# A change to a kernel

A Trainium2 kernel in Tile. Each change is traced through the code before it is run; then its result is given, and at the end why.

## The inputs

From the reference program:

~~~python
D_MODEL = 2048
BATCH = 1
SEQ = 256
DEPTH = 1
CHUNK = 64
Q_BLOCK = 128
FOX_HEADS = 8
FOX_HEAD_DIM = 128
FOX_WIDTH = FOX_HEADS * FOX_HEAD_DIM
CONV_WIDTH = 1024
CONV_K = 3
N_BRANCHES = 2
PLE_DIM = 256
N_GROUPS = 4
EXPERTS_PER_GROUP = 8
N_EXPERTS = N_GROUPS * EXPERTS_PER_GROUP
TOP_K_IN_GROUP = 2
EXPERT_FF = 512
NORM_EPS = 1e-6
IN_COLS = 3 * FOX_WIDTH + FOX_HEADS + 3 * CONV_WIDTH + N_BRANCHES * D_MODEL
kernel_name = "hybrid_fox_shortconv_hiermoe_block"
_drawn_inputs = setup_inputs
def setup_inputs(seed: int = 0) -> dict:
    key = jax.random.key(seed)
    ks = jax.random.split(key, 20)
    f32 = jnp.float32
    D, L = D_MODEL, DEPTH
    nrm = lambda k, shape, fan_in: jax.random.normal(k, shape, f32) * (fan_in ** -0.5)
    gain = lambda k, shape: 1.0 + 0.01 * jax.random.normal(k, shape, f32)
    return {
        "x": jax.random.normal(ks[0], (BATCH, SEQ, D), f32),
        "p": jax.random.normal(ks[1], (DEPTH, BATCH, SEQ, PLE_DIM), f32),
        "g_mix": gain(ks[2], (L, D)),
        "w_in": nrm(ks[3], (L, D, IN_COLS), D),
        "b_f": jax.random.uniform(ks[4], (L, FOX_HEADS), f32, 1.0, 4.0),
        "conv_w": nrm(ks[5], (L, CONV_K, CONV_WIDTH), CONV_K),
        "w_branch_a": nrm(ks[6], (L, FOX_WIDTH, D), FOX_WIDTH),
        "w_branch_b": nrm(ks[7], (L, CONV_WIDTH, D), CONV_WIDTH),
        "w_out": nrm(ks[8], (L, D, D), D),
        "g_ffn": gain(ks[9], (L, D)),
        "w_router_group": nrm(ks[10], (L, D, N_GROUPS), D),
        "b_router_group": 0.01 * jax.random.normal(ks[11], (L, N_GROUPS), f32),
        "w_router_expert": nrm(ks[12], (L, D, N_EXPERTS), D),
        "b_router_expert": 0.01 * jax.random.normal(ks[13], (L, N_EXPERTS), f32),
        "w_gate_up": nrm(ks[14], (L, N_EXPERTS, D, 2 * EXPERT_FF), D),
        "w_down": nrm(ks[15], (L, N_EXPERTS, EXPERT_FF, D), EXPERT_FF),
        "g_ple": gain(ks[16], (L, D)),
        "w_ple_gate": nrm(ks[17], (L, D, D), D),
        "w_ple_proj": nrm(ks[18], (L, PLE_DIM, D), PLE_DIM),
        "g_final": gain(ks[19], (D,)),
    }
def setup_inputs(seed=0):
    import zlib
    import numpy as np
    out = dict(_drawn_inputs(seed))
    spreads = {}
    factors = {'g_mix': 3.024,
     'g_ffn': 4.388,
     'b_router_group': 6.888,
     'b_router_expert': 8.0,
     'g_ple': 8.0,
     'g_final': 5.838}
    for name, (base, spread) in spreads.items():
        noise = np.random.default_rng([zlib.crc32(name.encode()), seed]).standard_normal(out[name].shape)
        drawn = base * np.exp(spread * noise) if base else spread * noise
        out[name] = __import__('jax').numpy.asarray(drawn.astype(out[name].dtype))
    for name, factor in factors.items():
        out[name] = (out[name] * factor).astype(out[name].dtype)
    return out
~~~

## The kernel

This version passes the check below. Parts that the changes do not touch are left out, as marked.

~~~python
from contextlib import ExitStack
import concourse.bass as bass
import concourse.tile as tile
from concourse import mybir
from concourse._compat import with_exitstack
F32 = mybir.dt.float32
FR = mybir.dt.float32r
BF = mybir.dt.bfloat16
I32 = mybir.dt.int32
U32 = mybir.dt.uint32
AF = mybir.ActivationFunctionType
OP = mybir.AluOpType
AX = mybir.AxisListType
P = 128
T = 256
NT = 2
D = 2048
KD = D // P
H = 8
FW = 1024
CW = 1024
NG = 4
EPG = 8
NE = 32
FF = 512
PD = 256
CAP = 32
EPS = 1e-6
BIG = 1024.0
NEG = -1.0e30
LOOK = 3
@with_exitstack
def block_kernel(
    ctx: ExitStack,
    tc: tile.TileContext,
    x, p, g_mix, w_in, b_f, conv_w, w_branch_a, w_branch_b, w_out, g_ffn,
    w_router_group, b_router_group, w_router_expert, b_router_expert,
    w_gate_up, w_down, g_ple, w_ple_gate, w_ple_proj, g_final, out,
):
    nc = tc.nc
    V, S, G, PE, SY = nc.vector, nc.scalar, nc.gpsimd, nc.tensor, nc.sync
    const = ctx.enter_context(tc.tile_pool(name="const", bufs=1))
    small = ctx.enter_context(tc.tile_pool(name="small", bufs=2))
    blocks = ctx.enter_context(tc.tile_pool(name="blocks", bufs=1))
    ev = ctx.enter_context(tc.tile_pool(name="ev", bufs=2))
    psum = ctx.enter_context(tc.tile_pool(name="psum", bufs=4, space=bass.MemoryType.PSUM))
    ctx.enter_context(tc.manual_schedule())
    uid = [0]
    def nm(s):
        uid[0] += 1
        return f"{s}_{uid[0]}"
    def acc():
        return psum.tile([P, 512], F32, name=nm("acc"), tag="acc")
    def tmp():
        return psum.tile([P, 512], F32, name=nm("tmp"), tag="tmp")
    def blk(b, shape, dt=F32):
        return blocks.tile(shape, dt, name=nm(f"b{b}"), tag=f"b{b}")
    xs = [blk(21 + t, [P, D]) for t in range(NT)]
    xr = x.rearrange("o (t p) d -> p (o t) d", p=P)
    def load_x(c):
        for t in range(NT):
            SY.dma_start(out=xs[t][:, c * 512:(c + 1) * 512], in_=xr[:, t, c * 512:(c + 1) * 512])
    load_x(0)
    jp = const.tile([P, P], I32, name="jp")
    G.iota(jp, pattern=[[1, P]], base=0, channel_multiplier=-1)
    ident = const.tile([P, P], F32, name="ident")
    V.tensor_scalar(ident, jp, 0.0, None, op0=OP.is_equal)
    gp = const.tile([72, P], F32, name="gp")
    S.dma_start(out=gp[0:16, :], in_=g_mix.rearrange("o (c p) -> (o c) p", p=P))
    S.dma_start(out=gp[16:32, :], in_=g_ffn.rearrange("o (c p) -> (o c) p", p=P))
    S.dma_start(out=gp[32:48, :], in_=g_ple.rearrange("o (c p) -> (o c) p", p=P))
    S.dma_start(out=gp[48:72, :], in_=conv_w.rearrange("o j (c p) -> (o j c) p", p=P))
    bfb = const.tile([P, H], F32, name="bfb")
    rb = const.tile([P, NG + NE], F32, name="rb")
    wr = const.tile([P, KD, NG + NE], F32, name="wr")
    pTt = const.tile([P, 2, T], F32, name="pTt")
    gps = tmp()
    PE.transpose(gps[:, 0:72], gp, ident[0:72, 0:72])
    gc = const.tile([P, 72], F32, name="gc")
    V.tensor_copy(gc, gps[:, 0:72])
    tri = const.tile([P, P], F32, name="tri")
    V.tensor_scalar(tri, jp, 0.0, None, op0=OP.is_ge)
    ones = const.tile([P, P], F32, name="ones")
    V.memset(ones, 1.0)
    ntri = const.tile([P, T], F32, name="ntri")
    V.tensor_scalar(ntri[:, 0:P], jp, 0.0, -1.0, op0=OP.is_ge, op1=OP.mult)
    V.memset(ntri[:, P:T], -1.0)
    mask = const.tile([P, P], F32, name="mask")
    V.tensor_scalar(mask, jp, 0.0, NEG, op0=OP.is_gt, op1=OP.mult)
    strib = const.tile([P, P], BF, name="strib")
    V.tensor_scalar(strib, jp, 0.0, None, op0=OP.is_gt)
    onesb = const.tile([P, P], BF, name="onesb")
    V.memset(onesb, 1.0)
    iof = const.tile([P, NE], F32, name="iof")
    G.iota(iof, pattern=[[1, NE]], base=0, channel_multiplier=0, allow_small_or_imprecise_dtypes=True)
    iob = const.tile([P, CAP], F32, name="iob")
    V.tensor_scalar(iob, iof[:, 0:CAP], -BIG, None, op0=OP.add)
    LG = const.tile([P, NT, 8], F32, name="LG")
    V.memset(LG, NEG)
    def rms(dst, parts):
        n = parts.shape[-1]
        ms = small.tile([P, NT], F32, name=nm("ms"), tag="ms")
        V.reduce_sum(ms, parts, axis=AX.X)
        V.tensor_scalar(ms, ms, 1.0 / D, EPS, op0=OP.mult, op1=OP.add)
        sq = small.tile([P, NT], F32, name=nm("sq"), tag="sq")
        S.activation(sq, ms, AF.Sqrt)
        V.reciprocal(dst, sq)
        t1 = small.tile([P, NT], F32, name=nm("t1"), tag="t1")
        V.tensor_mul(t1, dst, dst)
        V.tensor_mul(t1, t1, ms)
        V.tensor_scalar(t1, t1, -0.5, 1.5, op0=OP.mult, op1=OP.add)
        V.tensor_mul(dst, dst, t1)
    def split(h, l, src, scale=None):
        if scale is None:
            S.activation(h, src, AF.Copy)
            V.tensor_sub(l, src, h.bitcast(F32))
        else:
            S.activation(h, src, AF.Copy, scale=scale)
            V.scalar_tensor_tensor(l, src, scale, h.bitcast(F32), op0=OP.mult, op1=OP.subtract)
    fillers = []
    def pump(n=1):
        while n > 0 and fillers:
            try:
                next(fillers[0])
                n -= 1
            except StopIteration:
                fillers.pop(0)
    def drain():
        while fillers:
            pump()
    def rotate(lst):
        lst.append(lst.pop(0))
        return lst[-1]
    EARLY = [2, 3, 8, 9, 10, 11, 12, 13]
    free = EARLY + [18, 19, 20, 14, 15, 16, 17, 6, 7, 0, 1]
    def rot_blk(shape):
        return blk(rotate(free), shape)
    def retire(*bs):
        for b in bs:
            free.remove(b)
    class Experts:
        def __init__(self, alloc):
            self.alloc = alloc
            self.q = []
            self.n = 0
        def load_to(self, n):
            while self.n < min(n, 12 * NE):
                e, c = divmod(self.n, 12)
                if c < 8:
                    wt = self.alloc([P, 2, 2 * FF])
                    SY.dma_start(out=wt, in_=w_gate_up[0, e, 2 * c * P:(2 * c + 2) * P, :].rearrange(
                        "(k p) n -> p k n", p=P))
                else:
                    wt = self.alloc([P, D])
                    SY.dma_start(out=wt, in_=w_down[0, e, (c - 8) * P:(c - 7) * P, :])
                self.q.append(wt)
                self.n += 1
        def get(self, n):
            self.load_to(n + 1)
            return self.q.pop(0)
    ex1 = Experts(rot_blk)
    class Gemm:
        def __init__(self, spool, load):
            self.sp = spool
            self.load = load
            self.halves = []
            self.ns = 0
            self.nl = 0
            self.i = 0
            self.cur = {}
        def add(self, src, col, n, ks, acts, evac, before=None):
            cell = {}
            for k in range(0, ks, 2):
                self.halves.append((src, col, n, ks, k, acts, evac, before, cell))
        def load_to(self, j):
            while self.nl < min(j, len(self.halves)):
                src, col, n, ks, k, acts, evac, before, cell = self.halves[self.nl]
                if k % 4 == 0:
                    w = self.load([P, 4, n])
                    SY.dma_start(out=w, in_=src[0, k * P:(k + 4) * P, col:col + n].rearrange(
                        "(k p) n -> p k n", p=P))
                    cell[k] = w
                self.nl += 1
        def split_to(self, j):
            self.load_to(j)
            while self.ns < min(j, len(self.halves)):
                src, col, n, ks, k, acts, evac, before, cell = self.halves[self.ns]
                w = cell[k - k % 4]
                sb = self.sp([P, 2, 2, n])
                split(sb[:, 0], sb[:, 1], w[:, k % 4:k % 4 + 2, :])
                self.cur[self.ns] = sb
                self.ns += 1
        def run(self, upto=None, per=1):
            end = len(self.halves) if upto is None else upto
            while self.i < end:
                i = self.i
                src, col, n, ks, k, acts, evac, before, cell = self.halves[i]
                self.split_to(i + 1)
                if k == 0:
                    if before:
                        before()
                    cell["ps"] = [acc() for _ in range(NT)]
                self.split_to(i + 1 + LOOK)
                sb = self.cur.pop(i)
                for kk in range(2):
                    for t in range(NT):
                        ah, al = acts(k + kk, t)
                        o = cell["ps"][t][:, 0:n]
                        PE.matmul(o, ah, sb[:, 0, kk, :], start=(k + kk == 0), stop=False)
                        PE.matmul(o, ah, sb[:, 1, kk, :], start=False, stop=False)
                        PE.matmul(o, al, sb[:, 0, kk, :], start=False, stop=(k + kk == ks - 1))
                if k + 2 == ks:
                    evac(cell["ps"])
                self.i += 1
                if ks == KD and src is w_out and self.i % 3 == 0:
                    ex1.load_to(min(ex1.n + 1, len(EARLY)))
                pump(per)
    def pairs(h, l):
        return lambda k, t: (h[:, k, t * P:(t + 1) * P], l[:, k, t * P:(t + 1) * P])
    HT_H, HT_L = (0, 1), (2, 3)
    MG = ((4, 5), (6, 7))
    RING = [18, 19, 20]
    SPLIT = [14, 15, 16, 17]
    def ring(shape):
        return blk(rotate(RING), shape)
    def sblk(shape):
        return blk(rotate(SPLIT), shape, FR)
    r1 = const.tile([P, NT], F32, name="r1")
    rq = const.tile([P, NT], F32, name="rq")
    r2 = const.tile([P, NT], F32, name="r2")
    ss1 = const.tile([P, NT, 4], F32, name="ss1")
    ss2 = const.tile([P, NT, 4], F32, name="ss2")
    rps = None
    if True:
        hTh = [blk(b, [P, 8, T], FR) for b in HT_H]
        hTl = [blk(b, [P, 8, T], FR) for b in HT_L]
        def hact(k, t):
            sl = slice(t * P, (t + 1) * P)
            return hTh[k // 8][:, k % 8, sl], hTl[k // 8][:, k % 8, sl]
        g = Gemm(sblk, ring)
        def make_h(c4):
            for c in range(4 * c4, 4 * c4 + 4, 2):
                pv = tmp().rearrange("p (c t) -> p c t", c=2)
                for cc in range(2):
                    for t in range(NT):
                        PE.transpose(pv[:, cc, t * P:(t + 1) * P], xs[t][:, (c + cc) * P:(c + cc + 1) * P], ident)
                for cc in range(2):
                    split(hTh[c // 8][:, c % 8 + cc, :], hTl[c // 8][:, c % 8 + cc, :], pv[:, cc, :], gc[:, c + cc:c + cc + 1])
        qT = blk(4, [P, H, T])
        kT = blk(5, [P, H, T])
        vs = blk(6, [P, NT, FW])
        fs = small.tile([P, NT, H], F32, name="fs", tag="fs", bufs=1)
        ath = blk(8, [P, H, T], FR)
        atl = blk(9, [P, H, T], FR)
        bmh = blk(10, [P, H, T], FR)
        bml = blk(11, [P, H, T], FR)
        def norm1():
            for t in range(NT):
                for c in range(4):
                    jk = ev.tile([P, 512], F32, name=nm("jk"), tag="lg")
                    S.activation(jk, xs[t][:, c * 512:(c + 1) * 512], AF.Square, accum_out=ss1[:, t, c:c + 1])
                    if c % 2:
                        yield
            rms(r1, ss1)
            V.tensor_scalar(rq, r1, float(P) ** -0.5, None, op0=OP.mult)
            yield
        def late_loads():
            G.dma_start(out=bfb, in_=b_f.broadcast_to([P, H]))
            G.dma_start(out=rb[:, 0:NG], in_=b_router_group.broadcast_to([P, NG]))
            G.dma_start(out=rb[:, NG:], in_=b_router_expert.broadcast_to([P, NE]))
            G.dma_start(out=wr[:, :, 0:NG], in_=w_router_group.rearrange("o (k p) c -> p (o k) c", p=P))
            G.dma_start(out=wr[:, :, NG:], in_=w_router_expert.rearrange("o (k p) c -> p (o k) c", p=P))
            G.dma_start(out=psb, in_=p.rearrange("l o (t p) c -> p (l o t) c", p=P))
            yield
            for t in range(NT):
                pt = tmp()
                for c in range(2):
                    PE.transpose(pt[:, c * P:(c + 1) * P], psb[:, t, c * P:(c + 1) * P], ident)
                V.tensor_copy(pTt[:, :, t * P:(t + 1) * P], pt[:, 0:2 * P].rearrange("p (c t) -> p c t", c=2))
                yield
        psb = blk(13, [P, NT, PD])
        fillers.append(norm1())
        fillers.append(late_loads())
        def scaled(dst, ps, r, n=512):
            S.activation(dst[:, 0, :], ps[0][:, 0:n], AF.Copy, scale=r[:, 0:1])
            V.tensor_scalar(dst[:, 1, :], ps[1][:, 0:n], r[:, 1:2], None, op0=OP.mult)
        def qk_evac(dst, j, r):
            def f(ps):
                sbt = blk(12, [P, NT, 512])
                scaled(sbt, ps, r)
                def gen():
                    yield
                    for t in range(NT):
                        pt = tmp().rearrange("p (h t) -> p h t", h=4)
                        for h in range(4):
                            PE.transpose(pt[:, h, :], sbt[:, t, h * P:(h + 1) * P], ident)
                        V.tensor_copy(dst[:, 4 * j:4 * j + 4, t * P:(t + 1) * P], pt)
                        yield
                fillers.append(gen())
            return f
        for j in range(2):
            g.add(w_in, j * 512, 512, KD, hact, qk_evac(qT, j, rq))
        for j in range(2):
            g.add(w_in, FW + j * 512, 512, KD, hact, qk_evac(kT, j, r1))
        def attention():
            z = fs
            ab = small.tile([P, NT, H], F32, name="ab", tag="ab", bufs=1)
            S.activation(ab, z, AF.Abs)
            S.activation(ab, ab, AF.Exp, scale=-1.0)
            S.activation(ab, ab, AF.Ln, bias=1.0)
            lf = small.tile([P, NT, H], F32, name="lf", tag="lf", bufs=1)
            V.scalar_tensor_tensor(lf, z, 0.0, ab, op0=OP.min, op1=OP.subtract)
            yield
            cp = tmp()
            PE.matmul(cp[:, 0:H], tri, lf[:, 0, :], start=True, stop=True)
            PE.matmul(cp[:, H:2 * H], ones, lf[:, 0, :], start=True, stop=False)
            PE.matmul(cp[:, H:2 * H], tri, lf[:, 1, :], start=False, stop=True)
            cs = small.tile([P, NT, H], F32, name="cs", tag="cs", bufs=1)
            V.tensor_copy(cs, cp[:, 0:2 * H].rearrange("p (t h) -> p t h", t=NT))
            yield
            ncB = blk(7, [P, H, T])
            mb = mask[:, None, :].to_broadcast([P, 2, P])
            for h2 in range(0, H, 2):
                pn = tmp().rearrange("p (h t) -> p h t", h=2)
                for h in range(2):
                    PE.matmul(pn[:, h, :], lf[:, 0, h2 + h:h2 + h + 1].to_broadcast([P, P]), ntri,
                              start=True, stop=False)
                    PE.matmul(pn[:, h, P:T], lf[:, 1, h2 + h:h2 + h + 1].to_broadcast([P, P]), ntri[:, 0:P],
                              start=False, stop=True)
                S.activation(ncB[:, h2:h2 + 2, 0:P], pn[:, :, 0:P], AF.Copy)
                V.tensor_add(ncB[:, h2:h2 + 2, P:T], pn[:, :, P:T], mb)
                yield
            def logits(h):
                pl = tmp()
                PE.matmul(pl[:, 0:P], qT[:, h, 0:P], kT[:, h, 0:P], start=True, stop=True)
                PE.matmul(pl[:, P:P + T], qT[:, h, P:T], kT[:, h, :], start=True, stop=True)
                lg = ev.tile([P, 384], F32, name=nm("lg"), tag="lg")
                V.scalar_tensor_tensor(lg[:, 0:P], pl[:, 0:P], cs[:, 0, h:h + 1], ncB[:, h, 0:P],
                                       op0=OP.add, op1=OP.add)
                V.tensor_add(lg[:, 0:P], lg[:, 0:P], mask)
                V.scalar_tensor_tensor(lg[:, P:384], pl[:, P:384], cs[:, 1, h:h + 1], ncB[:, h, :],
                                       op0=OP.add, op1=OP.add)
                m = small.tile([P, 4], F32, name=nm("m"), tag="m")
                V.reduce_max(m[:, 0:1], lg[:, 0:P], axis=AX.X, negate=True)
                V.reduce_max(m[:, 1:2], lg[:, P:384], axis=AX.X, negate=True)
                S.activation(lg[:, 0:P], lg[:, 0:P], AF.Exp, bias=m[:, 0:1], accum_out=m[:, 2:3])
                S.activation(lg[:, P:384], lg[:, P:384], AF.Exp, bias=m[:, 1:2], accum_out=m[:, 3:4])
                V.reciprocal(m[:, 2:4], m[:, 2:4])
                V.tensor_scalar(lg[:, 0:P], lg[:, 0:P], m[:, 2:3], None, op0=OP.mult)
                V.tensor_scalar(lg[:, P:384], lg[:, P:384], m[:, 3:4], None, op0=OP.mult)
                return lg
            def ptrans(lg):
                pt = tmp()
                for i in range(3):
                    PE.transpose(pt[:, i * P:(i + 1) * P], lg[:, i * P:(i + 1) * P], ident)
                ptb = ev.tile([P, 384], F32, name=nm("pt"), tag="pt")
                S.activation(ptb, pt[:, 0:384], AF.Copy)
                return ptb
            def pv(h, ptb):
                po = tmp()
                PE.matmul(po[:, 0:T], vs[:, 0, h * P:(h + 1) * P], ptb[:, 0:T], start=True, stop=False)
                PE.matmul(po[:, P:T], vs[:, 1, h * P:(h + 1) * P], ptb[:, T:384], start=False, stop=True)
                split(ath[:, h, :], atl[:, h, :], po[:, 0:T])
# ... lines 364 to 375 left out
            def f(ps):
                n = 344 if j < 2 else 336
                for t in range(NT):
                    o = vs[:, t, j * 344:j * 344 + n]
                    if t == 0:
                        S.activation(o, ps[t][:, 0:n], AF.Copy, scale=r1[:, t:t + 1])
                    else:
                        V.tensor_scalar(o, ps[t][:, 0:n], r1[:, t:t + 1], None, op0=OP.mult)
                    if j == 2:
                        V.scalar_tensor_tensor(fs[:, t, :], ps[t][:, n:344], r1[:, t:t + 1], bfb,
                                               op0=OP.mult, op1=OP.add)
                if j == 2:
                    fillers.append(attention())
# ... lines 389 to 394 left out
        GA = C0 + CW
        GB = GA + D
        conv = {}
        def u_evac(j):
            def f(ps):
                ub = blk(12, [P, 2, NT, 512])
                scaled(ub[:, 0], ps, r1)
                conv["u"] = ub
            return f
        def cg_evac(j):
            def f(ps):
                us = conv["u"][:, 0]
                for t in range(NT):
                    V.scalar_tensor_tensor(us[:, t, :], ps[t], r1[:, t:t + 1], us[:, t, :],
                                           op0=OP.mult, op1=OP.mult)
                zy = blk(13, [P, 2, 4, T])
                zT, yT = zy[:, 0], zy[:, 1]
                conv["y"] = yT
                def gen():
                    yield
                    for t in range(NT):
                        pt = tmp().rearrange("p (h t) -> p h t", h=4)
                        for h in range(4):
                            PE.transpose(pt[:, h, :], us[:, t, h * P:(h + 1) * P], ident)
                        S.activation(zT[:, :, t * P:(t + 1) * P], pt, AF.Copy)
                        yield
                    for c in range(4):
                        w = [gc[:, 48 + 8 * k + 4 * j + c:49 + 8 * k + 4 * j + c] for k in range(3)]
                        V.tensor_scalar(yT[:, c, :], zT[:, c, :], w[2], None, op0=OP.mult)
                        V.scalar_tensor_tensor(yT[:, c, 1:T], zT[:, c, 0:T - 1], w[1], yT[:, c, 1:T],
                                               op0=OP.mult, op1=OP.add)
                        V.scalar_tensor_tensor(yT[:, c, 2:T], zT[:, c, 0:T - 2], w[0], yT[:, c, 2:T],
                                               op0=OP.mult, op1=OP.add)
                        if c % 2:
                            yield
                fillers.insert(0, gen())
            return f
        def bg_evac(j):
            def f(ps):
                sbt = conv["u"][:, 1]
                scaled(sbt, ps, r1)
                yT = conv["y"]
                def gen():
                    yield
                    for t in range(NT):
                        pt = tmp().rearrange("p (h t) -> p h t", h=4)
                        for h in range(4):
                            PE.transpose(pt[:, h, :], sbt[:, t, h * P:(h + 1) * P], ident)
                        sl = slice(t * P, (t + 1) * P)
                        V.tensor_mul(yT[:, :, sl], pt, yT[:, :, sl])
                        split(bmh[:, 4 * j:4 * j + 4, sl], bml[:, 4 * j:4 * j + 4, sl], yT[:, :, sl])
                        yield
                fillers.insert(0, gen())
# ... lines 448 to 454 left out
        def gate_evac(which):
            def f(ps):
                if which == "a":
                    sig["t"] = blk(12, [P, 2, NT, 512])
                sg = sig["t"][:, "ab".index(which)]
                for t in range(NT):
                    S.activation(sg[:, t, :], ps[t], AF.Sigmoid, scale=r1[:, t:t + 1])
                sig[which] = sg
            return f
        def a_evac(ps):
            sg = sig["a"]
            for t in range(NT):
                V.tensor_mul(sg[:, t, :], ps[t], sg[:, t, :])
        def b_evac(n):
            def f(ps):
                sa, sb_ = sig["a"], sig["b"]
                for t in range(NT):
                    V.tensor_mul(sb_[:, t, :], ps[t], sb_[:, t, :])
                    V.tensor_add(sa[:, t, :], sa[:, t, :], sb_[:, t, :])
                def gen():
                    yield
                    for t in range(NT):
                        pt = tmp().rearrange("p (h t) -> p h t", h=4)
                        for h in range(4):
                            PE.transpose(pt[:, h, :], sa[:, t, h * P:(h + 1) * P], ident)
                        mh, ml = merged[n // 2]
                        c0 = 4 * (n % 2)
                        split(mh[:, c0:c0 + 4, t * P:(t + 1) * P], ml[:, c0:c0 + 4, t * P:(t + 1) * P], pt)
                        yield
                fillers.insert(0, gen())
            return f
        def alloc_merged():
            drain()
            for i, bb in enumerate(MG):
                merged[i] = tuple(blk(b, [P, H, T], FR) for b in bb)
        aact = pairs(ath, atl)
        bact = pairs(bmh, bml)
        for n in range(4):
            g.add(w_in, GA + n * 512, 512, KD, hact, gate_evac("a"))
            g.add(w_in, GB + n * 512, 512, KD, hact, gate_evac("b"))
            g.add(w_branch_a, n * 512, 512, H, aact, a_evac, alloc_merged if n == 0 else None)
            g.add(w_branch_b, n * 512, 512, H, bact, b_evac(n))
        def mact(k, t):
            mh, ml = merged[k // 8]
            return mh[:, k % 8, t * P:(t + 1) * P], ml[:, k % 8, t * P:(t + 1) * P]
        x1g = {}
        def o_evac(n):
            def f(ps):
                sl = slice(n * 512, (n + 1) * 512)
                for t in range(NT):
                    V.tensor_add(xs[t][:, sl], ps[t], xs[t][:, sl])
                for t in range(NT):
                    jk = ev.tile([P, 512], F32, name=nm("jk"), tag="lg")
                    S.activation(jk, xs[t][:, sl], AF.Square, accum_out=ss2[:, t, n:n + 1])
                def gen():
                    nonlocal rps
                    if n == 0:
                        rps = tmp()
                    if n % 2 == 0:
                        x1g["t"] = blk(n // 2, [P, 8, T])
                    xg_ = x1g["t"][:, 4 * (n % 2):4 * (n % 2) + 4, :]
                    if n < 3:
                        yield
                    for t in range(NT):
                        pt = tmp().rearrange("p (h t) -> p h t", h=4)
                        for h in range(4):
                            PE.transpose(pt[:, h, :], xs[t][:, (4 * n + h) * P:(4 * n + h + 1) * P], ident)
                        V.tensor_mul(xg_[:, :, t * P:(t + 1) * P], pt,
                                     gc[:, 16 + 4 * n:20 + 4 * n].unsqueeze(2).to_broadcast([P, 4, P]))
                        yield
                    for h in range(4):
                        k = 4 * n + h
                        PE.matmul(rps[0:NG + NE, 0:T], wr[:, k, :], xg_[:, h, :], start=(k == 0), stop=(k == KD - 1))
                        if h % 2:
                            yield
                fillers.append(gen())
            return f
        for n in range(4):
            g.add(w_out, n * 512, 512, KD, mact, o_evac(n), drain if n == 0 else None)
        for c in range(4):
            g.load_to(2 * c + 1)
            if c < 3:
                load_x(c + 1)
            make_h(c)
            g.split_to(c + 1)
        g.run()
        drain()
        rms(r2, ss2)
        lT = small.tile([NG + NE, T], F32, name="lT", tag="lT", bufs=1)
        V.tensor_copy(lT, rps[0:NG + NE, 0:T])
        pr = tmp()
        for t in range(NT):
            PE.transpose(pr[:, t * 36:(t + 1) * 36], lT[:, t * P:(t + 1) * P], ident[0:36, 0:36])
        LE = small.tile([P, NT, NE], F32, name="LE", tag="LE", bufs=1)
        for t in range(NT):
            V.scalar_tensor_tensor(LG[:, t, 0:NG], pr[:, t * 36:t * 36 + NG], r2[:, t:t + 1], rb[:, 0:NG],
                                   op0=OP.mult, op1=OP.add)
            V.scalar_tensor_tensor(LE[:, t, :], pr[:, t * 36 + NG:(t + 1) * 36], r2[:, t:t + 1], rb[:, NG:],
                                   op0=OP.mult, op1=OP.add)
    gm8 = small.tile([P, NT, 8], F32, name="gm8", tag="gm8", bufs=1)
    gi8 = small.tile([P, NT, 8], U32, name="gi8", tag="gi8", bufs=1)
    for t in range(NT):
        V.max(gm8[:, t, :], LG[:, t, :])
        V.max_index(gi8[:, t, :], gm8[:, t, :], LG[:, t, :])
    gif = small.tile([P, NT, 1], F32, name="gif", tag="gif", bufs=1)
    V.tensor_copy(gif, gi8[:, :, 0:1])
    pen = small.tile([P, NT, NG], F32, name="pen", tag="pen", bufs=1)
    V.tensor_tensor(pen, iof[:, None, 0:NG].to_broadcast([P, NT, NG]), gif.to_broadcast([P, NT, NG]),
                    op=OP.not_equal)
    V.tensor_scalar(pen, pen, NEG, None, op0=OP.mult)
# ... lines 565 to 567 left out
    v8 = small.tile([P, NT, 8], F32, name="v8", tag="v8", bufs=1)
    i8 = small.tile([P, NT, 8], U32, name="i8", tag="i8", bufs=1)
# ... lines 570 to 572 left out
    i2 = small.tile([P, NT, 2], F32, name="i2", tag="i2", bufs=1)
    V.tensor_copy(i2, i8[:, :, 0:2])
    M1 = small.tile([P, NT, NE], F32, name="M1", tag="M1", bufs=1)
    M2 = small.tile([P, NT, NE], F32, name="M2", tag="M2", bufs=1)
    Mb = small.tile([P, NT, NE], BF, name="Mb", tag="Mb", bufs=1)
# ... lines 578 to 585 left out
    pos = const.tile([P, NT, NE], F32, name="pos")
# ... lines 587 to 591 left out
    mx = small.tile([P, 1], F32, name="mx", tag="mx", bufs=1)
    V.reduce_max(mx, cn[:, 0:NE], axis=AX.X)
    ge = small.tile([P, 8], F32, name="ge", tag="ge", bufs=1)
    V.tensor_scalar(ge, iof[:, 0:8], float(CAP), mx[:, 0:1], op0=OP.mult, op1=OP.is_lt)
    nrf = small.tile([P, 1], F32, name="nrf", tag="nrf", bufs=1)
    V.reduce_sum(nrf, ge, axis=AX.X)
    nri = const.tile([P, 1], I32, name="nri")
    V.tensor_copy(nri, nrf)
    iob4 = iob[:, None, :].to_broadcast([P, 4, CAP])
    Wt = const.tile([P, NT, NE], F32, name="Wt")
    def weights():
        gm = small.tile([P, NT], F32, name="gm", tag="gm", bufs=1)
        V.tensor_scalar(gm, gm8[:, :, 0], -1.0, None, op0=OP.mult)
        vm = small.tile([P, NT], F32, name="vm", tag="vm", bufs=1)
        V.tensor_scalar(vm, v8[:, :, 0], -1.0, None, op0=OP.mult)
        sm = small.tile([P, NT, 2], F32, name="sm", tag="sm", bufs=1)
        eg = small.tile([P, NT, 8], F32, name="eg", tag="eg", bufs=1)
        ee = small.tile([P, NT, NE], F32, name="ee", tag="ee", bufs=1)
        pk = small.tile([P, NT, 2], F32, name="pk", tag="pk", bufs=1)
# ... lines 611 to 616 left out
        den = small.tile([P, NT, 1], F32, name="den", tag="den", bufs=1)
        V.reduce_sum(den, pk, axis=AX.X)
        V.reciprocal(den, den)
        V.tensor_tensor(pk, pk, sm[:, :, 0:1].to_broadcast([P, NT, 2]), op=OP.mult)
        V.tensor_tensor(pk, pk, den.to_broadcast([P, NT, 2]), op=OP.mult)
# ... lines 622 to 624 left out
    x2 = [None, None]
    def quad_sel(q):
        SS = ev.tile([P, 2, NT, 4, CAP], F32, name=nm("SS"), tag="lg")
        Sq, Sr = SS[:, 0], SS[:, 1]
        for t in range(NT):
            V.tensor_tensor(Sq[:, t], pos[:, t, 4 * q:4 * q + 4].unsqueeze(2).to_broadcast([P, 4, CAP]), iob4,
                            op=OP.is_equal)
            V.tensor_scalar(Sr[:, t], Sq[:, t], r2[:, t:t + 1], None, op0=OP.mult)
        return Sq, Sr
    def gather(xg, Sr, c4):
        ps = tmp().rearrange("p (c s) -> p c s", c=4)
        for c in range(4):
            k = 4 * c4 + c
            for t in range(NT):
                PE.matmul(ps[:, c, :], xs[t][:, k * P:(k + 1) * P], Sr[:, t].rearrange("p e s -> p (e s)"),
                          start=(t == 0), stop=(t == 1))
        V.tensor_mul(xg[:, 4 * c4:4 * c4 + 4, :], ps,
                     gc[:, 16 + 4 * c4:20 + 4 * c4].unsqueeze(2).to_broadcast([P, 4, P]))
    def quad_wsel(Sq, q):
        SwT = small.tile([P, T], F32, name=nm("SwT"), tag="SwT", bufs=1)
        ps = tmp()
        for t in range(NT):
            Sw = small.tile([P, 4, CAP], F32, name=nm("Sw"), tag="Sw", bufs=1)
            V.tensor_tensor(Sw, Sq[:, t], Wt[:, t, 4 * q:4 * q + 4].unsqueeze(2).to_broadcast([P, 4, CAP]),
                            op=OP.mult)
            PE.transpose(ps[:, t * P:(t + 1) * P], Sw.rearrange("p e s -> p (e s)"), ident)
        V.tensor_copy(SwT, ps[:, 0:T])
        return SwT
    def gate_up(e, i, xg, c, gu, ex):
        wt = ex.get(12 * e + c)
        for kk in range(2):
            k = 2 * c + kk
            wv = wt[:, kk, :].rearrange("p (a b) -> p a b", a=2)
            for j in range(4):
                PE.matmul(gu[32 * j:32 * j + 32, 0:2 * P], xg[:, k, CAP * i:CAP * i + CAP],
                          wv[:, :, P * j:P * j + P], start=(k == 0), stop=(k == KD - 1), tile_position=(0, 32 * j))
    def hidden(gu):
        hh = ev.tile([P, 2, P], F32, name=nm("hh"), tag="pt")
        sg, hT = hh[:, 0], hh[:, 1]
        S.activation(sg, gu[:, 0:P], AF.Sigmoid)
        V.tensor_mul(sg, gu[:, 0:P], sg)
        V.tensor_mul(sg, gu[:, P:2 * P], sg)
        ph = tmp()
        PE.transpose(ph[:, 0:P], sg, ident)
        S.activation(hT, ph[:, 0:P], AF.Copy)
        return hT
    def down(e, i, hT, y4, ex):
        py = acc()
        for f in range(4):
            wt = ex.get(12 * e + 8 + f)
            for c in range(4):
                PE.matmul(py[32 * c:32 * c + 32, :], hT[:, 32 * f:32 * f + 32], wt[:, 512 * c:512 * c + 512],
                          start=(f == 0), stop=(f == 3), tile_position=(0, 32 * c))
        for c in range(4):
            o = y4[CAP * i:CAP * i + CAP, 512 * c:512 * c + 512]
            if c % 2 == 0:
                S.activation(o, py[32 * c:32 * c + 32, :], AF.Copy)
            else:
                V.tensor_copy(o, py[32 * c:32 * c + 32, :])
    def combine(SwT, y4, base):
        for c in range(4):
            sl = slice(512 * c, 512 * c + 512)
            for t in range(NT):
                ps = acc()
                PE.matmul(ps, SwT[:, t * P:(t + 1) * P], y4[:, sl], start=True, stop=True)
                V.tensor_add(x2[t][:, sl], ps, base[t][:, sl])
    ss3 = const.tile([P, NT, 4], F32, name="ss3")
    ss4 = const.tile([P, NT, 4], F32, name="ss4")
    r3 = const.tile([P, NT], F32, name="r3")
    r4 = const.tile([P, NT], F32, name="r4")
    ppl = []
    def ple_proj():
        ws = []
        for c in range(2):
            wt = rot_blk([P, D])
            SY.dma_start(out=wt, in_=w_ple_proj[0, c * P:(c + 1) * P, :])
            ws.append(wt)
        for t in range(NT):
            ppl.append(blk(12 + t, [P, D]))
            for n in range(4):
                ps = acc()
                for c in range(2):
                    PE.matmul(ps, pTt[:, c, t * P:(t + 1) * P], ws[c][:, 512 * n:512 * n + 512],
                              start=(c == 0), stop=(c == 1))
                S.activation(ppl[t][:, 512 * n:512 * n + 512], ps, AF.Copy)
    def experts(ex, first):
        for q in range(8):
# ... lines 712 to 715 left out
            for i in range(4):
# ... lines 717 to 729 left out
                hT = hidden(gu)
                if first and q == 0 and i == 0:
                    weights()
                if i == 0:
                    SwT = quad_wsel(Sq, q)
                if first and q == 7 and i == 1:
                    ple_proj()
                down(e, i, hT, y4, ex)
            if first and q == 0:
                x2[:] = [blk(t, [P, D]) for t in range(NT)]
                combine(SwT, y4, xs)
            else:
                combine(SwT, y4, x2)
    experts(ex1, True)
    gfb = blk(6, [P, D])
    S.dma_start(out=gfb, in_=g_final.rearrange("(o d) -> o d", o=1).broadcast_to([P, D]))
    xT = {}
    def xact(k, t):
        xh, xl = xT[k // 8]
        return xh[:, k % 8, t * P:(t + 1) * P], xl[:, k % 8, t * P:(t + 1) * P]
    PG = [2, 3, 8, 9, 10, 11, 7]
    g2 = Gemm(sblk, lambda sh: blk(rotate(PG), sh))
    def p_evac(n):
        def f(ps):
            sl = slice(512 * n, 512 * n + 512)
            for t in range(NT):
                sg = ev.tile([P, 512], F32, name=nm("sgp"), tag="lg")
                S.activation(sg, ps[t], AF.Sigmoid, scale=r3[:, t:t + 1])
                V.tensor_mul(sg, sg, ppl[t][:, sl])
                V.tensor_add(x2[t][:, sl], x2[t][:, sl], sg)
                S.activation(sg, x2[t][:, sl], AF.Square, accum_out=ss4[:, t, n:n + 1])
        return f
    for n in range(4):
        g2.add(w_ple_gate, n * 512, 512, KD, xact, p_evac(n))
    g2.load_to(2 * len(PG))
    g2.split_to(LOOK + 1)
    nr = nc.values_load(nri[0:1, 0:1], min_val=1, max_val=8)
    with tc.For_i(1, nr, 1):
        V.tensor_scalar(pos, pos, -float(CAP), None, op0=OP.add)
        experts(Experts(ring), False)
    PG += RING
    for i in range(2):
        xT[i] = (blk(4 + i, [P, 8, T], FR), blk(21 + i, [P, 8, T], FR))
    def ple_in(c4):
        for t in range(NT):
            sl = slice(c4 * 512, (c4 + 1) * 512)
            jk = ev.tile([P, 512], F32, name=nm("jk"), tag="lg")
            S.activation(jk, x2[t][:, sl], AF.Square, accum_out=ss3[:, t, c4:c4 + 1])
        for c in range(4 * c4, 4 * c4 + 4, 2):
            pv = tmp().rearrange("p (c t) -> p c t", c=2)
            for cc in range(2):
                for t in range(NT):
                    PE.transpose(pv[:, cc, t * P:(t + 1) * P], x2[t][:, (c + cc) * P:(c + cc + 1) * P], ident)
            for cc in range(2):
                xh, xl = xT[(c + cc) // 8]
                split(xh[:, (c + cc) % 8, :], xl[:, (c + cc) % 8, :], pv[:, cc, :], gc[:, 32 + c + cc:33 + c + cc])
    for c4 in range(4):
        ple_in(c4)
    rms(r3, ss3)
    g2.run()
    rms(r4, ss4)
    orr = out.rearrange("o (t p) d -> p (o t) d", p=P)
    for t in range(NT):
        for h in range(2):
            sl = slice(h * 1024, (h + 1) * 1024)
            V.scalar_tensor_tensor(x2[t][:, sl], x2[t][:, sl], r4[:, t:t + 1], gfb[:, sl], op0=OP.mult, op1=OP.mult)
            SY.dma_start(out=orr[:, t, sl], in_=x2[t][:, sl])
_INS = ["x", "p", "g_mix", "w_in", "b_f", "conv_w", "w_branch_a", "w_branch_b", "w_out", "g_ffn",
        "w_router_group", "b_router_group", "w_router_expert", "b_router_expert",
        "w_gate_up", "w_down", "g_ple", "w_ple_gate", "w_ple_proj", "g_final"]
def kernel(**inputs):
    import numpy as _np
# ... lines 802 to 804 left out
    from concourse.bass_utils import run_bass_kernel_spmd as _run
    nc = _bacc.Bacc("TRN2", target_bir_lowering=False, num_devices=1)
    arrays, args = {}, []
    for name in _INS:
        a = _np.ascontiguousarray(inputs[name])
        arrays[f"in_{name}_dram"] = a
        args.append(nc.dram_tensor(f"in_{name}_dram", a.shape, _mybir.dt.from_np(a.dtype), kind="ExternalInput").ap())
    args.append(nc.dram_tensor("out_0_dram", (1, T, D), _mybir.dt.float32, kind="ExternalOutput").ap())
# ... lines 813 to 817 left out
~~~

## The check

Each version is built for the chip and then run in the instruction-level simulator with its race detector on. The run must end, and the outputs must be finite and agree with the reference within bounds. A version can fail by a data race, a semaphore race, a deadlock, NaN or inf, wrong values, a read of memory that it has not written, or a refusal by the build. The simulator fills memory that was never written with NaN and refuses most reads of bytes that still belong to an earlier tile. Tile gives a tile its slot at its first write; tiles of one tag take their slots in the order in which the code first writes them, while other ready work may be reordered; a deadlock over slots is found when the kernel is built.

## Change 1, to the kernel above

~~~diff
--- before.py
+++ after.py
@@ -43,6 +43,7 @@
     small = ctx.enter_context(tc.tile_pool(name="small", bufs=2))
     blocks = ctx.enter_context(tc.tile_pool(name="blocks", bufs=1))
     ev = ctx.enter_context(tc.tile_pool(name="ev", bufs=2))
+    dram = ctx.enter_context(tc.tile_pool(name="dram", bufs=1, space=bass.MemoryType.DRAM))
     psum = ctx.enter_context(tc.tile_pool(name="psum", bufs=4, space=bass.MemoryType.PSUM))
     ctx.enter_context(tc.manual_schedule())
     uid = [0]
@@ -60,16 +61,16 @@
     def load_x(c):
         for t in range(NT):
             SY.dma_start(out=xs[t][:, c * 512:(c + 1) * 512], in_=xr[:, t, c * 512:(c + 1) * 512])
+    gp = const.tile([72, P], F32, name="gp")
+    SY.dma_start(out=gp[0:16, :], in_=g_mix.rearrange("o (c p) -> (o c) p", p=P))
+    S.dma_start(out=gp[16:32, :], in_=g_ffn.rearrange("o (c p) -> (o c) p", p=P))
+    S.dma_start(out=gp[32:48, :], in_=g_ple.rearrange("o (c p) -> (o c) p", p=P))
+    S.dma_start(out=gp[48:72, :], in_=conv_w.rearrange("o j (c p) -> (o j c) p", p=P))
     load_x(0)
     jp = const.tile([P, P], I32, name="jp")
     G.iota(jp, pattern=[[1, P]], base=0, channel_multiplier=-1)
     ident = const.tile([P, P], F32, name="ident")
     V.tensor_scalar(ident, jp, 0.0, None, op0=OP.is_equal)
-    gp = const.tile([72, P], F32, name="gp")
-    S.dma_start(out=gp[0:16, :], in_=g_mix.rearrange("o (c p) -> (o c) p", p=P))
-    S.dma_start(out=gp[16:32, :], in_=g_ffn.rearrange("o (c p) -> (o c) p", p=P))
-    S.dma_start(out=gp[32:48, :], in_=g_ple.rearrange("o (c p) -> (o c) p", p=P))
-    S.dma_start(out=gp[48:72, :], in_=conv_w.rearrange("o j (c p) -> (o j c) p", p=P))
     bfb = const.tile([P, H], F32, name="bfb")
     rb = const.tile([P, NG + NE], F32, name="rb")
     wr = const.tile([P, KD, NG + NE], F32, name="wr")
@@ -131,8 +132,8 @@
     def rotate(lst):
         lst.append(lst.pop(0))
         return lst[-1]
-    EARLY = [2, 3, 8, 9, 10, 11, 12, 13]
-    free = EARLY + [18, 19, 20, 14, 15, 16, 17, 6, 7, 0, 1]
+    EARLY = [1, 2, 3, 8, 9, 10, 11, 12, 13, 20]
+    free = EARLY + [18, 19, 14, 15, 16, 17, 6, 7, 0]
     def rot_blk(shape):
         return blk(rotate(free), shape)
     def retire(*bs):
@@ -212,7 +213,9 @@
                 if k + 2 == ks:
                     evac(cell["ps"])
                 self.i += 1
-                if ks == KD and src is w_out and self.i % 3 == 0:
+                if src is w_out and 20 in RING and self.nl >= len(self.halves) - 26:
+                    RING.remove(20)
+                if src is w_out and self.i % 3 == 0:
                     ex1.load_to(min(ex1.n + 1, len(EARLY)))
                 pump(per)
     def pairs(h, l):
@@ -265,12 +268,14 @@
             V.tensor_scalar(rq, r1, float(P) ** -0.5, None, op0=OP.mult)
             yield
         def late_loads():
-            G.dma_start(out=bfb, in_=b_f.broadcast_to([P, H]))
-            G.dma_start(out=rb[:, 0:NG], in_=b_router_group.broadcast_to([P, NG]))
-            G.dma_start(out=rb[:, NG:], in_=b_router_expert.broadcast_to([P, NE]))
-            G.dma_start(out=wr[:, :, 0:NG], in_=w_router_group.rearrange("o (k p) c -> p (o k) c", p=P))
-            G.dma_start(out=wr[:, :, NG:], in_=w_router_expert.rearrange("o (k p) c -> p (o k) c", p=P))
-            G.dma_start(out=psb, in_=p.rearrange("l o (t p) c -> p (l o t) c", p=P))
+            for _ in range(6):
+                yield
+            SY.dma_start(out=bfb, in_=b_f.broadcast_to([P, H]))
+            SY.dma_start(out=rb[:, 0:NG], in_=b_router_group.broadcast_to([P, NG]))
+            SY.dma_start(out=rb[:, NG:], in_=b_router_expert.broadcast_to([P, NE]))
+            SY.dma_start(out=wr[:, :, 0:NG], in_=w_router_group.rearrange("o (k p) c -> p (o k) c", p=P))
+            SY.dma_start(out=wr[:, :, NG:], in_=w_router_expert.rearrange("o (k p) c -> p (o k) c", p=P))
+            SY.dma_start(out=psb, in_=p.rearrange("l o (t p) c -> p (l o t) c", p=P))
             yield
             for t in range(NT):
                 pt = tmp()
@@ -305,8 +310,11 @@
         def attention():
             z = fs
             ab = small.tile([P, NT, H], F32, name="ab", tag="ab", bufs=1)
-            S.activation(ab, z, AF.Abs)
+            V.tensor_scalar(ab, z, -1.0, None, op0=OP.mult)
+            V.tensor_tensor(ab, ab, z, op=OP.max)
+            yield
             S.activation(ab, ab, AF.Exp, scale=-1.0)
+            yield
             S.activation(ab, ab, AF.Ln, bias=1.0)
             lf = small.tile([P, NT, H], F32, name="lf", tag="lf", bufs=1)
             V.scalar_tensor_tensor(lf, z, 0.0, ab, op0=OP.min, op1=OP.subtract)
@@ -319,16 +327,20 @@
             V.tensor_copy(cs, cp[:, 0:2 * H].rearrange("p (t h) -> p t h", t=NT))
             yield
             ncB = blk(7, [P, H, T])
-            mb = mask[:, None, :].to_broadcast([P, 2, P])
-            for h2 in range(0, H, 2):
-                pn = tmp().rearrange("p (h t) -> p h t", h=2)
-                for h in range(2):
-                    PE.matmul(pn[:, h, :], lf[:, 0, h2 + h:h2 + h + 1].to_broadcast([P, P]), ntri,
-                              start=True, stop=False)
-                    PE.matmul(pn[:, h, P:T], lf[:, 1, h2 + h:h2 + h + 1].to_broadcast([P, P]), ntri[:, 0:P],
-                              start=False, stop=True)
-                S.activation(ncB[:, h2:h2 + 2, 0:P], pn[:, :, 0:P], AF.Copy)
-                V.tensor_add(ncB[:, h2:h2 + 2, P:T], pn[:, :, P:T], mb)
+            crow = dram.tile([H, T], F32, name="crow")
+            ct = tmp()
+            PE.matmul(ct[0:H, 0:T], lf[:, 0, :], ntri, start=True, stop=False)
+            PE.matmul(ct[0:H, P:T], lf[:, 1, :], ntri[:, 0:P], start=False, stop=True)
+            cts = small.tile([H, T], F32, name="cts", tag="cts", bufs=1)
+            V.tensor_copy(cts, ct[0:H, 0:T])
+            SY.dma_start(out=crow, in_=cts)
+            SY.dma_start(out=ncB, in_=crow.rearrange("h t -> (h t)").rearrange("(o n) -> o n", o=1).broadcast_to(
+                [P, H * T]).rearrange("p (h t) -> p h t", h=H))
+            for _ in range(4):
+                yield
+            for h4 in range(0, H, 4):
+                V.tensor_add(ncB[:, h4:h4 + 4, P:T], ncB[:, h4:h4 + 4, P:T],
+                             mask[:, None, :].to_broadcast([P, 4, P]))
                 yield
             def logits(h):
                 pl = tmp()
@@ -510,9 +522,8 @@
                     nonlocal rps
                     if n == 0:
                         rps = tmp()
-                    if n % 2 == 0:
-                        x1g["t"] = blk(n // 2, [P, 8, T])
-                    xg_ = x1g["t"][:, 4 * (n % 2):4 * (n % 2) + 4, :]
+                        x1g["t"] = blk(0, [P, 2, 4, T])
+                    xg_ = x1g["t"][:, n % 2]
                     if n < 3:
                         yield
                     for t in range(NT):
@@ -530,13 +541,14 @@
                 fillers.append(gen())
             return f
         for n in range(4):
-            g.add(w_out, n * 512, 512, KD, mact, o_evac(n), drain if n == 0 else None)
+            g.add(w_out, n * 512, 512, KD, mact, o_evac(n))
         for c in range(4):
             g.load_to(2 * c + 1)
             if c < 3:
                 load_x(c + 1)
             make_h(c)
-            g.split_to(c + 1)
+            if c:
+                g.run(2 * c, 0)
         g.run()
         drain()
         rms(r2, ss2)
@@ -669,18 +681,18 @@
         S.activation(hT, ph[:, 0:P], AF.Copy)
         return hT
     def down(e, i, hT, y4, ex):
-        py = acc()
+        py = [acc(), acc()]
         for f in range(4):
             wt = ex.get(12 * e + 8 + f)
             for c in range(4):
-                PE.matmul(py[32 * c:32 * c + 32, :], hT[:, 32 * f:32 * f + 32], wt[:, 512 * c:512 * c + 512],
+                PE.matmul(py[c % 2][32 * c:32 * c + 32, :], hT[:, 32 * f:32 * f + 32], wt[:, 512 * c:512 * c + 512],
                           start=(f == 0), stop=(f == 3), tile_position=(0, 32 * c))
         for c in range(4):
             o = y4[CAP * i:CAP * i + CAP, 512 * c:512 * c + 512]
             if c % 2 == 0:
-                S.activation(o, py[32 * c:32 * c + 32, :], AF.Copy)
+                S.activation(o, py[0][32 * c:32 * c + 32, :], AF.Copy)
             else:
-                V.tensor_copy(o, py[32 * c:32 * c + 32, :])
+                V.tensor_copy(o, py[1][32 * c:32 * c + 32, :])
     def combine(SwT, y4, base):
         for c in range(4):
             sl = slice(512 * c, 512 * c + 512)
@@ -751,17 +763,27 @@
     g2 = Gemm(sblk, lambda sh: blk(rotate(PG), sh))
     def p_evac(n):
         def f(ps):
+            if n == 0:
+                drain()
             sl = slice(512 * n, 512 * n + 512)
+            sgs = []
             for t in range(NT):
                 sg = ev.tile([P, 512], F32, name=nm("sgp"), tag="lg")
                 S.activation(sg, ps[t], AF.Sigmoid, scale=r3[:, t:t + 1])
-                V.tensor_mul(sg, sg, ppl[t][:, sl])
-                V.tensor_add(x2[t][:, sl], x2[t][:, sl], sg)
-                S.activation(sg, x2[t][:, sl], AF.Square, accum_out=ss4[:, t, n:n + 1])
+                sgs.append(sg)
+            if n == 3:
+                dum = small.tile([P, 1], F32, name="dum", tag="dum", bufs=1)
+                S.activation(dum, ss3[:, 0, 0:1], AF.Sqrt)
+            for t in range(NT):
+                V.tensor_mul(sgs[t], sgs[t], ppl[t][:, sl])
+                V.tensor_add(x2[t][:, sl], x2[t][:, sl], sgs[t])
+                S.activation(sgs[t], x2[t][:, sl], AF.Square, accum_out=ss4[:, t, n:n + 1])
+            for t in range(NT):
+                V.tensor_mul(x2[t][:, sl], x2[t][:, sl], gfb[:, sl])
         return f
     for n in range(4):
         g2.add(w_ple_gate, n * 512, 512, KD, xact, p_evac(n))
-    g2.load_to(2 * len(PG))
+    g2.load_to(8)
     g2.split_to(LOOK + 1)
     nr = nc.values_load(nri[0:1, 0:1], min_val=1, max_val=8)
     with tc.For_i(1, nr, 1):
@@ -771,10 +793,6 @@
     for i in range(2):
         xT[i] = (blk(4 + i, [P, 8, T], FR), blk(21 + i, [P, 8, T], FR))
     def ple_in(c4):
-        for t in range(NT):
-            sl = slice(c4 * 512, (c4 + 1) * 512)
-            jk = ev.tile([P, 512], F32, name=nm("jk"), tag="lg")
-            S.activation(jk, x2[t][:, sl], AF.Square, accum_out=ss3[:, t, c4:c4 + 1])
         for c in range(4 * c4, 4 * c4 + 4, 2):
             pv = tmp().rearrange("p (c t) -> p c t", c=2)
             for cc in range(2):
@@ -783,16 +801,30 @@
             for cc in range(2):
                 xh, xl = xT[(c + cc) // 8]
                 split(xh[:, (c + cc) % 8, :], xl[:, (c + cc) % 8, :], pv[:, cc, :], gc[:, 32 + c + cc:33 + c + cc])
+    def norm3():
+        for c4 in range(4):
+            for t in range(NT):
+                sl = slice(c4 * 512, (c4 + 1) * 512)
+                jk = ev.tile([P, 512], F32, name=nm("jk"), tag="lg")
+                S.activation(jk, x2[t][:, sl], AF.Square, accum_out=ss3[:, t, c4:c4 + 1])
+                yield
+        rms(r3, ss3)
+        yield
+    fillers.append(norm3())
     for c4 in range(4):
         ple_in(c4)
-    rms(r3, ss3)
+        if c4:
+            g2.run(2 * c4, 2 if c4 < 3 else 1)
     g2.run()
     rms(r4, ss4)
     orr = out.rearrange("o (t p) d -> p (o t) d", p=P)
-    for t in range(NT):
-        for h in range(2):
-            sl = slice(h * 1024, (h + 1) * 1024)
-            V.scalar_tensor_tensor(x2[t][:, sl], x2[t][:, sl], r4[:, t:t + 1], gfb[:, sl], op0=OP.mult, op1=OP.mult)
+    for h in range(4):
+        for t in range(NT):
+            sl = slice(h * 512, (h + 1) * 512)
+            if t == 0:
+                S.activation(x2[t][:, sl], x2[t][:, sl], AF.Copy, scale=r4[:, t:t + 1])
+            else:
+                V.tensor_scalar(x2[t][:, sl], x2[t][:, sl], r4[:, t:t + 1], None, op0=OP.mult)
             SY.dma_start(out=orr[:, t, sl], in_=x2[t][:, sl])
 _INS = ["x", "p", "g_mix", "w_in", "b_f", "conv_w", "w_branch_a", "w_branch_b", "w_out", "g_ffn",
         "w_router_group", "b_router_group", "w_router_expert", "b_router_expert",
~~~

### Trace

1. Hunks in diff order.
 - A DRAM pool `dram` is added.
 - The `gp` loads move ahead of `load_x(0)`, with one part on SY.
 - `EARLY` gains blocks 1 and 20; `free` is reordered.
 - `Gemm.run` removes 20 from `RING` during `w_out`.
 - `late_loads` gains six leading yields and moves to SY.
 - `attention` computes |z| on Vector, and `ncB` comes through a DRAM row `crow`.
 - `x1g` becomes one tile in block 0.
 - The `drain` before `w_out` goes.
 - The load loop now calls `g.run(2 * c, 0)`.
 - `down` takes two `acc` banks.
 - `p_evac` drains at n = 0, keeps two `sg` tiles and multiplies by `gfb`; `g2.load_to(8)`.
 - `norm3` becomes a filler; `g2.run` interleaves with `ple_in`; the final scaling splits over two engines.

2. `gp`: four DMAs write rows 0:16, 16:32, 32:48 and 48:72, all 72 rows, before `PE.transpose(gps[:, 0:72], gp, ...)`. `load_x(0)` and `gp` use different tiles. This part is sound.

3. `EARLY` and `RING`. `free` still holds 19 distinct blocks. `w_out` has 4 × 8 = 32 halves. After half len-32, `nl` is len-28; after half len-30 it is len-26, so 20 leaves `RING` then. Extra expert loads come at each third `i`, and block 20 is the tenth. Does a later `w_out` weight still want block 20? No: `ring` rotates over 18 and 19 from then on, and the splits that read the last tile in 20 come well before that tenth load is consumed. Block 1 is `hTh[1]`, whose last readers are the `hact` matmuls of `gate_evac("b")` at n = 3, emitted before `w_out`. The two-block ring also serves `Experts(ring)` in the loop; the look-ahead there is in the left-out part of `experts`, so it is not judged.

4. `attention`. `ab` = max(-z, z) is |z|. `ct[0:H, 0:T]` starts its group with `lf[:, 0]` against `ntri`, and the second matmul adds on columns P:T: one group, one bank. `cts` goes out to `crow`, then `crow` comes back into `ncB`. The Trainium skill says a DMA that reads what an earlier DMA wrote must wait on its completion semaphore, since the same queue does not order the two; `crow` is a pool tile, so that dependence is tracked as RAW. The mask lands on P:T of `ncB`, and `logits` adds it on 0:P for t = 0. The values match the old ones.

5. `x1g` in block 0: [P, 2, 4, T] is 2·4·256·4 = 8192 bytes, as before. n = 2 overwrites half 0 after the router matmuls of n = 0, a WAR on one tile. The block's former tile `hTh[0]` has its last reader before `w_out`.

6. The dropped `drain`. `b_evac(3)` inserts its generator at the front. The pump after the last branch half reaches the first yield; the pump after `w_out` half 0 emits t = 0, and after half 1 emits t = 1. `merged[1]` is first read at k = 8, which is half 4. The write comes first in the code.

7. The load loop. At c = 1, `g.run(2, 0)` runs halves 0 and 1 (k = 0..3), with `make_h(0)` and `make_h(1)` emitted. At c = 2, halves 2 and 3; at c = 3, halves 4 and 5 (k = 8..11), with `make_h` up to 3 emitted. The operands of these matmuls exist. Ring slots: half 6 loads the fourth tile at i = 3 into block 18, after halves 0 and 1 were split. No cycle here.

8. The second argument is `per`, and `run` ends each trip with `pump(per)`. With `per = 0`, `while n > 0 and fillers` never enters, so no filler advances through halves 0 to 5. What depends on a filler by then? `rq` and `r1` are written only in `norm1`, the first entry in `fillers`: `rms(r1, ss1)` and `V.tensor_scalar(rq, r1, ...)`. `norm1` yields after c = 1 and c = 3 for each t, four yields, and writes both statistics on its fifth `next`.

9. Counting before the change: `g.run()` started at i = 0 and pumped once per half. The first group (KD = 16, two k per half) ends at i = 7, where `if k + 2 == ks: evac(cell["ps"])` runs before that trip's pump. Pumps after i = 0..6 make seven, and five are needed, so `rq` was written before the first evacuation.

10. Counting after the change: `self.i` is 6 when the loop over c ends. `g.run()` does half 6 and pumps once, which emits the squares of t = 0, c = 0 and c = 1 and stops at the first yield. Half 7 then calls `evac`, which is `qk_evac(qT, 0, rq)`. Its `f` calls `scaled(sbt, ps, r)` at once, not inside `gen`: `S.activation(dst[:, 0, :], ps[0][:, 0:n], AF.Copy, scale=r[:, 0:1])` and `V.tensor_scalar(..., r[:, 1:2], ...)`. Both read `rq`.

11. Does anything else write `rq` or drain earlier? `g.add(w_in, j * 512, ...)` for `qT` passes no `before`. `make_h`, `load_x` and `load_to` do not pump. The `drain()` in `alloc_merged` comes far later, and the only new drain is in `p_evac`. `rq` is declared with `const.tile` and has no memset. So the reads precede every write of that tile in the code; dependences follow code order, so the later write cannot feed them. The `rq` bytes are unwritten at the read, on every schedule.

12. The other end. `g2.run` at c4 = 1, 2, 3 pumps 4 + 4 + 2 = 10 times, and `p_evac(0)` also drains, so `r3` is written before its read. `xT` for halves 0..5 is ready, and the x2 updates follow all of `ple_in`. `sgs` needs two "lg" slots and there are two. `gfb` multiplies after the Square, and the final pass applies `r4`, the same product.

13. `down`: c = 0 and 2 go to `py[0]`, quadrants 0 and 2; c = 1 and 3 to `py[1]`, quadrants 1 and 3. The Trainium skill makes zero regions bank × quadrant, so each start clears only its own group. ScalarE reads one bank and VectorE the other. Whether four "acc" slots cover `gu` as well lies partly in left-out lines.

14. Weighing: one certain fault, `rq` read by the first evacuation before `norm1` has written it; the remaining places close or rest on left-out lines. The forecast is that the check stops on a read of a tile never written. NaN reaching later values would be the same fault seen later, so it ranks second.

Verdict before the run: it reads memory that it has not written, or goes out of bounds (chance of passing: 4 in 100).

### Result

The version deadlocked.

~~~text
DeadlockException: Deadlock detected!
Tile b12_69_514 (needed by I-515, InstActivation from kernel.py::290) is waiting for a slot of tag 'b12' of pool 'blocks' (bufs=1); all of that tag's slots are held by b12_45_357.
Tile b18_81_612 (needed by I-613, InstDMACopy from kernel.py::181) is waiting for a slot of tag 'b18' of pool 'blocks' (bufs=1); all of that tag's slots are held by b18_67_497.
If the tiles on a line above must be live at the same time, raise bufs= for their tag or give some of them another tag.
  line 845, in kernel: with _tile.TileContext(nc) as tc:
~~~

## Trying a fix

I-515 is the `scaled` activation that first writes the second `blk(12, ...)`; b12_45_357 is the first, whose readers are the transposes in the generator of `qk_evac(qT, 0, rq)`. That generator queues behind `norm1` (5 yields) and `late_loads` (6 + 1 + 2 = 9), and needs 3 `next` calls itself: 17 pumps before half 15's evacuation. `g.run(2 * c, 0)` gives none, and halves 6 to 14 give 9, so those readers are emitted after I-515. The b18 line most likely follows, since later splits queue behind I-515 on ScalarE. The zero `per` set it off, helped by the six yields. A repair must supply 8 pumps, at least 4 of them before half 7 reads `rq` (step 10). Pumping inside the load loop could read `xs` before `load_x(3)`, so they belong after it.

~~~diff
--- before.py
+++ after.py
@@ -550,4 +550,5 @@
             if c:
                 g.run(2 * c, 0)
+        pump(8)
         g.run()
         drain()
~~~

The eight pumps emit all of `norm1` and three empty yields of `late_loads`, after every `load_x`. `rq` is then written before half 7, and the ninth pump of halves 6 to 14 is the seventeenth, which emits the last transpose of the first b12 tile just before half 15. There is no slack, but none is needed. The main risk is a fault hidden behind this one: the two-block `RING` or block 1 in `EARLY` against the left-out look-ahead in `experts`. Chance of passing: 70 in 100.

The patched version passed the check.

The run confirms that eight pumps clear the deadlock and that the check then finds nothing; the version was not run on a chip. The patch cures the fault and gives up interleaving `norm1` with halves 6 to 10. "A repair must supply 8 pumps" and "There is no slack" are false: splits reach half 18, so readers emitted before half 19 suffice. Halves 6 to 18 give 13 pumps, so by count four added pumps would meet the 17, and the five that `rq` needs; that was not run. Pumping by `g.run` endangers `xs` only at c = 1. The `experts` risk rested on left-out lines.

## Why change 1 failed

A write that waits for a slot closes a cycle only if some use of the tile in it, a read or a write, belongs to that same instruction or stands behind work that waits for that write. Here `LOOK = 3` has emitted splits up to half 18 when half 15 is evacuated. Transposes emitted by the pump after half 18 could still run while ACT stands. The pumps numbered 16 and 17, which emit them, instead follow halves 21 and 22 on PE, and half 19 needs a split queued behind the stalled activation.

`pump(8)` puts the last transposes right after half 14, before the second evacuation, which is earlier than the rule asks. The slot rule is from the message, the counts from the code. In the first kernel fifteen pumps came before half 15 and met a need of eleven. By the same counts neither part of the change closes this cycle alone: with only the zero `per`, 13 pumps by half 18 meet a need of 11, and with only the six yields, 19 meet 17.

On a chip. The build stops while the instructions are being ordered, so no program exists and nothing reaches a chip.

The trace in hindsight. Step 8 asked "What depends on a filler by then?" and looked only at `rq` and `r1`. The release of block 12 depends on a filler as well: `fillers.append(gen())` in `qk_evac`. Step 7 closed with "No cycle here" after looking at weight slots in the first halves; no step ran the loop to the second evacuation, nor added the six new yields of `late_loads` to the pump count. Those counts and the reach of the splits were all in the printed code.

The finding of steps 8 to 11 holds as code: one pump precedes the first evacuation, and `rq` needs five. It was not run, since the build stopped first. Step 14's "the remaining places close or rest on left-out lines" was false: the lines of block 12 are printed and do not close, and a slot deadlock is found at build, before any read. The patched version does not have the `rq` fault: eight added pumps and half 6's make nine.

To carry over. When a change alters how often deferred generators are pumped or how long one ahead of them is, count pumps up to the write that reuses a slot whose readers sit in a generator. If those readers are emitted after that write, check whether they stand behind work that waits for it; the split look-ahead decides that here.
